# A change to a kernel

A Trainium2 kernel in Tile. Each change is traced through the code before it is run; then its result is given, and at the end why.

## The inputs

From the reference program:

~~~python
D_MODEL = 1024
BATCH = 1
SEQ = 128
DEPTH = 2
DEC_BATCH = 1
DEC_SEQ = 256
PAST_LEN = 128
GRID_W = 64
D_FF = 2816
S5_WIDTH = 512
S5_GROUP = 16
S5_GROUPS = S5_WIDTH // S5_GROUP
S5_STATE = 64
CONV_WIDTH = 256
CONV_K = 31
SG_WIDTH = 256
SG_CHUNK = 128
SG_HEADS = 4
SG_HEAD_DIM = SG_WIDTH // SG_HEADS
N_BRANCH = 3
IN_COLS = S5_WIDTH + 2 * CONV_WIDTH + 2 * SG_WIDTH
N_MOD = 9
EPS = 1e-6
kernel_name = 'hybrid_s5_conv_sgmlp_diffusion_step'
_first_inputs = setup_inputs
_narrow_inputs = setup_inputs
~~~

The reference program's inputs, by name, type and shape:

~~~text
x_prompt: float32 [1, 128, 1024]
x_sample: float32 [1, 256, 1024]
state_ssm: float32 [1, 2, 2, 32, 64, 2]
c: float32 [1, 1024]
c_ctx: float32 [1024]
w_mod: float32 [2, 1024, 9216]
b_mod: float32 [2, 9216]
norm_g: float32 [2, 3, 1024]
ffn_w1: float32 [2, 2, 1024, 5632]
ffn_w2: float32 [2, 2, 2816, 1024]
w_in: float32 [2, 1024, 1536]
w_gate: float32 [2, 1024, 3072]
b_gate: float32 [2, 3072]
s5_a_re: float32 [2, 2, 32, 64]
s5_a_im: float32 [2, 2, 32, 64]
s5_log_dt: float32 [2, 2, 32]
s5_b_re: float32 [2, 2, 32, 64, 16]
s5_b_im: float32 [2, 2, 32, 64, 16]
s5_c_re: float32 [2, 2, 32, 16, 64]
s5_c_im: float32 [2, 2, 32, 16, 64]
s5_d: float32 [2, 512]
s5_w_glu: float32 [2, 512, 512]
w_br_a: float32 [2, 512, 1024]
conv_w: float32 [2, 31, 256]
conv_b: float32 [2, 256]
conv_ln_g: float32 [2, 256]
conv_ln_b: float32 [2, 256]
w_br_b: float32 [2, 256, 1024]
sg_ln_g: float32 [2, 256]
sg_ln_b: float32 [2, 256]
sg_w: float32 [2, 4, 128, 128]
sg_b: float32 [2, 4, 128]
w_br_c: float32 [2, 256, 1024]
w_out: float32 [2, 1024, 1024]
final_g: float32 [1024]
~~~

## The kernel

This version passes the check below. Parts that the changes do not touch are left out, as marked.

~~~python
import math
from collections import deque
from functools import partial
from contextlib import ExitStack, nullcontext
import concourse.bass as bass
import concourse.tile as tile
from concourse import mybir
from concourse._compat import with_exitstack
from concourse.masks import make_identity
F32 = mybir.dt.float32
F32R = mybir.dt.float32r
I32 = mybir.dt.int32
AF = mybir.ActivationFunctionType
ALU = mybir.AluOpType
PSUM = bass.MemoryType.PSUM
DRAM = bass.MemoryType.DRAM
P = 128
DEPTH = 2
D = 1024
KD = D // P
NCTX = 128
NLAT = 256
NT = NCTX + NLAT
NX = NT + 2
SEGS = ((0, 0, NCTX), (1, NCTX, NT))
GRID_W = 64
DFF = 2816
FT = DFF // P
CHUNKS = ((0, 8), (8, 16), (16, 22))
NMOD = 9
EPS = 1e-6
G = 32
H = 16
PS = 64
TC = 8
CC = NCTX // TC
CL = NLAT // TC
NCH = CC + CL
EC = CC + 1
EL = CL + 1
NE = EC + EL
CONV_K = 31
PADW = CONV_K // 2
CW = NT + 3 * PADW
CO = CW - 2 * PADW
WU = 1024
MG = 2048
TWO_PI = 2.0 * math.pi
GELU_A = 0.044715
GELU_S = 2.0 * math.sqrt(2.0 / math.pi)
@with_exitstack
def hybrid_step(ctx: ExitStack, tc: tile.TileContext, I, pos_r, pos_c, y_prompt, y_sample, new_state):
# ... lines 53 to 55 left out
    cst = ctx.enter_context(tc.tile_pool(name="cst", bufs=1))
    wrp = ctx.enter_context(tc.tile_pool(name="wrp", bufs=3))
    whp = ctx.enter_context(tc.tile_pool(name="whp", bufs=3))
    hp = ctx.enter_context(tc.tile_pool(name="hp", bufs=1))
    ap_ = ctx.enter_context(tc.tile_pool(name="ap", bufs=8))
    tp = ctx.enter_context(tc.tile_pool(name="tp", bufs=2))
    mx = ctx.enter_context(tc.tile_pool(name="mx", bufs=1))
    sp = ctx.enter_context(tc.tile_pool(name="sp", bufs=1))
    ps_mm = ctx.enter_context(tc.tile_pool(name="ps_mm", bufs=4, space=PSUM))
    ps_ax = ctx.enter_context(tc.tile_pool(name="ps_ax", bufs=2, space=PSUM))
    ps_tb = ctx.enter_context(tc.tile_pool(name="ps_tb", bufs=2, space=PSUM))
    drm = ctx.enter_context(tc.tile_pool(name="drm", bufs=1, space=DRAM))
    def mm_bank():
        return ps_mm.tile([P, 512], F32, tag="mm", name="mm")
    def ax_bank():
        return ps_ax.tile([P, 512], F32, tag="ax", name="ax")
    def tb_bank():
        return ps_tb.tile([P, 512], F32, tag="tb", name="tb")
    def tmp(name, n=NT):
        if n <= 16:
            return tp.tile([P, n], F32, tag="tiny", name=name, bufs=8)
        return tp.tile([P, n], F32, tag="t", name=name, bufs=11)
    def c4(shape, name):
        return sp.tile(shape, F32, tag="c4", name=name, bufs=5)
    def c3(shape, name):
        return sp.tile(shape, F32, tag="c3", name=name, bufs=5)
    def c2(shape, name):
        return sp.tile(shape, F32, tag="c2", name=name, bufs=7)
    def m6(shape, name, dt=F32):
        return mx.tile(shape, dt, tag="m6", name=name, bufs=4)
    def s1(shape, name):
        return sp.tile(shape, F32, tag="s1", name=name, bufs=7)
    def tt(out, a, b, op, eng=None):
        (eng or dve).tensor_tensor(out, a, b, op=op)
    def mul(out, a, b, eng=None):
        tt(out, a, b, ALU.mult, eng)
    def add(out, a, b, eng=None):
        tt(out, a, b, ALU.add, eng)
    def sub(out, a, b, eng=None):
        tt(out, a, b, ALU.subtract, eng)
    def ts_(out, a, s1, s2=None, op0=ALU.mult, op1=None):
        if s2 is None:
            dve.tensor_scalar(out, a, s1, None, op0=op0)
        else:
            dve.tensor_scalar(out, a, s1, s2, op0=op0, op1=op1)
    def stt(out, a, s, b, op0=ALU.mult, op1=ALU.add):
        dve.scalar_tensor_tensor(out, a, s, b, op0=op0, op1=op1)
    def split(full, hi, lo):
        act.activation(hi, full, AF.Copy)
        sub(lo, full, hi.bitcast(F32))
    ident = cst.tile([P, P], F32, tag="ident", name="ident")
    make_identity(nc, ident)
    ones = cst.tile([P, P], F32, tag="ones", name="ones")
    pool.memset(ones, 1.0)
    eps_t = cst.tile([P, 1], F32, tag="eps", name="eps_t")
    pool.memset(eps_t, EPS)
    def transpose(out, in_, rows):
        pe.transpose(out, in_, ident[:rows, :rows])
    early = {"on": True}
    def ahead():
        return nullcontext() if early["on"] else tc.high_priority()
    def wraw(src, kt, ncol):
        raw = wrp.tile([P, WU], F32, tag="wr", name="wr")
        with ahead():
            nc.sync.dma_start(
                raw[:, : kt * ncol].rearrange("p (k c) -> p k c", c=ncol),
                src.rearrange("(k p) c -> p k c", p=P),
            )
        return raw
    def emit_unit(src):
        kt, ncol = src.shape[0] // P, src.shape[1]
        raw = wraw(src, kt, ncol)
        n = kt * ncol
        hi = whp.tile([P, WU], F32R, tag="wh", name="wh")
        lo = whp.tile([P, WU], F32R, tag="wl", name="wl")
        with ahead():
            split(raw[:, :n], hi[:, :n], lo[:, :n])
        return (
            hi[:, :n].rearrange("p (k c) -> p k c", c=ncol),
            lo[:, :n].rearrange("p (k c) -> p k c", c=ncol),
        )
    LOOK = 2
# ... lines 138 to 140 left out
    def prefetch(i):
        while len(ready) <= min(i, len(seq) - 1):
            ready.append(emit_unit(seq[len(ready)]))
    def next_unit(src):
        i = state["i"]
        state["i"] = i + 1
        assert str(seq[i]) == str(src), (i, seq[i], src)
        prefetch(i + LOOK)
        u = ready[i]
        ready[i] = None
        return u
    def proj_srcs(srcs):
        n = srcs[0].shape[0] // P
        return [s[k0 * P : k1 * P, :] for k0, k1 in kparts(n) for s in srcs]
    def mm3(out, w, x, k, cols, first, last):
        wh, wl = w
        xh, xl = x
        pe.matmul(out, wh[:, k, cols], xh, start=first, stop=False)
        pe.matmul(out, wh[:, k, cols], xl, start=False, stop=False)
        pe.matmul(out, wl[:, k, cols], xh, start=False, stop=last)
        for _ in range(3):
            if small:
                small.popleft()()
    small = deque()
    def flush():
        while small:
            small.popleft()()
    def mcols(m):
        return slice(m * P, (m + 1) * P)
    tracks = []
    def track(gen, rate, start=0):
        tracks.append([gen, rate, -start * rate])
    def tick():
        flush()
        for t in list(tracks):
            t[2] += t[1]
            while t[2] >= 1.0:
                t[2] -= 1.0
                try:
                    next(t[0])
                except StopIteration:
                    tracks.remove(t)
                    break
    def drain():
        for t in tracks:
            for _ in t[0]:
                pass
        tracks.clear()
    def kparts(n):
        return [(k, min(k + 4, n)) for k in range(0, n, 4)]
    def proj(srcs, xs, nt=NT, kfirst=False):
        n = srcs[0].shape[0] // P
        out = [(mm_bank(), mm_bank()) for _ in srcs]
        for k0, k1 in kparts(n):
            for s, o in zip(srcs, out):
                u = next_unit(s[k0 * P : k1 * P, :])
                if kfirst:
                    order = [(k, m) for k in range(k0, k1) for m in range(2)]
                else:
                    order = [(k, m) for m in range(2) for k in range(k0, k1)]
                for k, m in order:
                    mm3(o[m][:, :nt], u, xs[k], k - k0, mcols(m), k == 0, k == n - 1)
                tick()
        return out if len(srcs) > 1 else out[0]
    x = [cst.tile([P, NT], F32, tag=f"x{k}", name=f"x{k}") for k in range(KD)]
    tok = {}
    def load_tokens():
        posr = tmp("posr", 4 * (NLAT // GRID_W)).rearrange("p (k r) -> p k r", k=4)
        posc = tmp("posc", 4 * GRID_W).rearrange("p (k c) -> p k c", k=4)
        raws = []
        for t in range(3):
            raw = c4([P, D], "xraw")
            src = I["x_prompt"][0] if t == 0 else I["x_sample"][0, (t - 1) * P : t * P, :]
            nc.sync.dma_start(raw, src)
            raws.append(raw)
        nc.scalar.dma_start(posr, pos_r)
        nc.scalar.dma_start(posc, pos_c)
        tok["x"] = raws, posr, posc
    def tokens(k):
        raws, posr, posc = tok["x"]
        b = mm_bank()
        for t in range(3):
            transpose(b[:, t * P : (t + 1) * P], raws[t][:, k * P : (k + 1) * P], P)
        act.activation(x[k][:, :NCTX], b[:, :NCTX], AF.Copy)
        xv = x[k][:, NCTX:].rearrange("p (r c) -> p r c", c=GRID_W)
        bv = b[:, NCTX:NT].rearrange("p (r c) -> p r c", c=GRID_W)
        nr = NLAT // GRID_W
        if k < 4:
            pv = posr[:, k, :].unsqueeze(2).to_broadcast([P, nr, GRID_W])
        else:
            pv = posc[:, k - 4, :].unsqueeze(1).to_broadcast([P, nr, GRID_W])
        add(xv, bv, pv)
    pv_t = []
    bm_t = []
    def vector_rows(l, q):
        rows = tmp("rows", P)
        rows2 = tmp("rowsb", P)[:76, :]
        q.dma_start(rows2[0:72, :], I["b_mod"][l].rearrange("(k p) -> k p", p=P))
        q.dma_start(rows2[72:74, :], I["sg_ln_g"][l].rearrange("(k p) -> k p", p=P))
        q.dma_start(rows2[74:76, :], I["sg_ln_b"][l].rearrange("(k p) -> k p", p=P))
        r0 = 0
        for nm, pat in (
            ("norm_g", "i (k p) -> (i k) p"),
            ("b_gate", "(k p) -> k p"),
            ("s5_d", "(k p) -> k p"),
            ("conv_b", "(k p) -> k p"),
            ("conv_ln_g", "(k p) -> k p"),
            ("conv_ln_b", "(k p) -> k p"),
            ("conv_w", "t (k p) -> (t k) p"),
            ("final_g", "(k p) -> k p"),
        ):
            src = (I[nm] if nm == "final_g" else I[nm][l]).rearrange(pat, p=P)
            q.dma_start(rows[r0 : r0 + src.shape[0], :], src)
            r0 += src.shape[0]
        return rows, rows2
    def load_vectors(l, rows, rows2):
        b = ax_bank()
        transpose(b[:, :P], rows, P)
        pv = cst.tile([P, P], F32, tag=f"pv{l}", name=f"pv{l}")
        act.activation(pv, b[:, :P], AF.Copy)
        pv_t.append(pv)
        b = ax_bank()
        transpose(b[:, :76], rows2, 76)
        bm = cst.tile([P, 76], F32, tag=f"bm{l}", name=f"bm{l}")
        act.activation(bm, b[:, :76], AF.Copy)
        bm_t.append(bm)
    def svec(l, i):
        return bm_t[l][:, 72 + i : 73 + i]
    silu_c = cst.tile([P, KD, 32], F32, tag="silu_c", name="silu_c")
    def cond_rows():
        pool.memset(silu_c, 0.0)
        crow = tmp("crow", P)[:16, :]
        nc.scalar.dma_start(crow[0:8, :], I["c_ctx"].rearrange("(k p) -> k p", p=P))
        nc.scalar.dma_start(crow[8:16, :], I["c"][0].rearrange("(k p) -> k p", p=P))
        return crow
    def load_cond(crow):
        b = ax_bank()
        transpose(b[:, :16], crow, 16)
        for s in range(2):
            act.activation(silu_c[:, :, s], b[:, 8 * s : 8 * s + 8], AF.Silu)
    mod_t = [cst.tile([P, 72, 2], F32, tag=f"mod{l}", name=f"mod{l}") for l in range(DEPTH)]
    sc_t = [[cst.tile([P, KD, 2], F32, tag=f"sc{l}{i}", name=f"sc{l}{i}") for i in range(3)] for l in range(DEPTH)]
    gt_t = [[cst.tile([P, KD, 2], F32, tag=f"gt{l}{i}", name=f"gt{l}{i}") for i in range(3)] for l in range(DEPTH)]
    def mod_group(l, q):
        half = isinstance(q, tuple)
        if half:
            c0 = q[1] * 512
            starts = [c0, c0 + 256, D + c0, D + c0 + 256]
            parts = [I["w_mod"][l][:, :MG].rearrange("r (a b c) -> r a b c", a=2, b=2)[:, :, q[1], :]]
        else:
            n = min(MG, NMOD * D - q * MG)
            starts = [q * MG + i * n // 4 for i in range(4)]
            parts = [I["w_mod"][l][:, q * MG + c : q * MG + c + WU] for c in range(0, n, WU)]
        w = WU * len(parts) // 4
        nb = w // P
        def load(k):
            raws = []
            for src in parts:
                raw = c4([P, WU], "modw") if half and k > 3 else m6([P, WU], "modw")
                dst = raw.rearrange("p (a c) -> p a c", a=2) if half else raw
                with ahead():
                    nc.sync.dma_start(dst, src[k * P : (k + 1) * P])
                raws.append(raw)
            return raws
        if half:
            loaded = [load(k) for k in range(KD)]
            yield
        b = ax_bank()
        for k in range(KD):
            raws = loaded[k] if half else load(k)
            for s in range(4):
                i, c = divmod(s * w, WU)
                pe.matmul(
                    b[32 * s : 32 * s + 32, :w],
                    silu_c[:, k, :],
                    raws[i][:, c : c + w],
                    start=(k == 0),
                    stop=(k == KD - 1),
                    skip_group_check=True,
                )
            yield
        ev = sp.tile([P, 512], F32, tag="c2", name="modev", bufs=7)
        act.activation(ev[:, :w], b[:, :w], AF.Copy)
        yield
        b2 = ax_bank()
        for j in range(nb):
            transpose(b2[:, j * P : (j + 1) * P], ev[:, j * P : (j + 1) * P], P)
        src = b2[:, :w].rearrange("p (b s r) -> p b s r", s=4, r=32)
        for s, c0 in enumerate(starts):
            j0 = c0 // P
            bias = bm_t[l][:, j0 : j0 + nb].unsqueeze(2).to_broadcast([P, nb, 2])
            add(mod_t[l][:, j0 : j0 + nb, :], src[:, :, s, 0:2], bias)
    pick = cst.tile([P, 2, 32], F32, tag="pick", name="pick")
    pool.memset(pick, 0.0)
    for s_ in range(2):
        pool.memset(pick[:, s_, s_ : s_ + 1], 1.0)
    def mod_wide(l, c0, n=WU):
        acc = [c4([P, WU], f"macc{s}") for s in range(2)]
        for k in range(KD):
            raw = m6([P, WU], "modw")
            with ahead():
                nc.sync.dma_start(raw, I["w_mod"][l][k * P : (k + 1) * P, c0 : c0 + WU])
            for s in range(2):
                if k == 0:
                    act.activation(acc[s], raw, AF.Copy, scale=silu_c[:, k, s : s + 1])
                else:
                    stt(acc[s], raw, silu_c[:, k, s : s + 1], acc[s])
                yield
        w = WU // 4
        b = ax_bank()
        for s in range(4):
            for i in range(2):
                pe.matmul(
                    b[32 * s : 32 * s + 32, :w],
                    pick[:, i, :],
                    acc[i][:, s * w : (s + 1) * w],
                    start=(i == 0),
                    stop=(i == 1),
                    skip_group_check=True,
                )
        yield
        mod_out(l, b, [c0 + s * w for s in range(4)], w)
        yield
    def mod_out(l, b, starts, w):
        nb = w // P
        ev = sp.tile([P, 512], F32, tag="c2", name="modev", bufs=7)
        act.activation(ev[:, :w], b[:, :w], AF.Copy)
        b2 = ax_bank()
        for j in range(nb):
            transpose(b2[:, j * P : (j + 1) * P], ev[:, j * P : (j + 1) * P], P)
        src = b2[:, :w].rearrange("p (b s r) -> p b s r", s=4, r=32)
        for s, c0 in enumerate(starts):
            j0 = c0 // P
            bias = bm_t[l][:, j0 : j0 + nb].unsqueeze(2).to_broadcast([P, nb, 2])
            add(mod_t[l][:, j0 : j0 + nb, :], src[:, :, s, 0:2], bias)
    def mod_vec(l, i):
        return mod_t[l][:, 8 * i : 8 * i + 8, :]
    def norm_scale(l, i, k0=0, k1=KD):
        g = pv_t[l][:, 8 * i + k0 : 8 * i + k1].unsqueeze(2).to_broadcast([P, k1 - k0, 2])
        stt(sc_t[l][i][:, k0:k1, :], mod_vec(l, 3 * i + 1)[:, k0:k1, :], 1.0, g, op0=ALU.add, op1=ALU.mult)
    def gate_scale(l, i):
        ts_(gt_t[l][i], mod_vec(l, 3 * i + 2), 1.0 if i == 1 else 0.5)
    class Stats:
        def __init__(self):
            self.acc = None
            self.std = tmp("std", 4)
            self.loaded = False
        def on(self, m):
            sq = tmp("sq")
            act.activation(sq, x[m], AF.Square)
            if m == 0:
                self.acc = sq
            elif m < KD - 1:
                nacc = tmp("sqacc") if m == 1 else self.acc
                add(nacc, self.acc, sq)
                self.acc = nacc
            else:
                self.last = sq
            if m == 4 and not self.loaded:
                self.preload(sq)
        def preload(self, t):
            act.activation(self.std[:, 3:4], t[:, 0:1], AF.Sqrt, bias=eps_t)
            self.loaded = True
        def finish(self, b):
            cs = [slice(t * P, (t + 1) * P) for t in range(3)]
            for t in range(3):
                pe.matmul(b[:, t : t + 1], self.acc[:, cs[t]], ones[:, 0:1], start=True, stop=False)
                pe.matmul(b[:, t : t + 1], self.last[:, cs[t]], ones[:, 0:1], start=False, stop=True)
            act.activation(self.std[:, :3], b[:, :3], AF.Sqrt, bias=eps_t, scale=1.0 / D)
            self.rstd = tmp("rstd", 4)
            dve.reciprocal(self.rstd, self.std)
    def diag_rows(cols):
        dg = tmp("diag")
        for t in range(3):
            ts_(dg[:, t * P : (t + 1) * P], ident, cols[:, t : t + 1])
        return dg
    def bcast_diag(dg):
        b = ax_bank()
        pe.matmul(b[:, :NT], ones, dg, start=True, stop=True)
        return b
    class Lead:
        def __init__(self, l, i):
            self.sh = mod_vec(l, 3 * i)
            self.sc = sc_t[l][i]
            self.st = Stats()
            self.xs = []
            self.hs = []
        def raw(self):
            k = len(self.xs)
            hi = ap_.tile([P, NX], F32R, tag="ah", name="xh")
            lo = ap_.tile([P, NX], F32R, tag="al", name="xl")
            dve.tensor_copy(hi[:, NT:], self.sh[:, k, :])
            sub(lo[:, NT:], self.sh[:, k, :], hi[:, NT:].bitcast(F32))
            for s, a, e in SEGS:
                act.activation(hi[:, a:e], x[k][:, a:e], AF.Copy, scale=self.sc[:, k, s : s + 1])
                stt(
                    lo[:, a:e], x[k][:, a:e], self.sc[:, k, s : s + 1], hi[:, a:e].bitcast(F32),
                    op0=ALU.mult, op1=ALU.subtract,
                )
            self.xs.append((hi, lo))
        def steps(self):
            self.st.finish(ax_bank())
            dg = diag_rows(self.st.rstd)
            yield
            b = bcast_diag(dg)
            rb = tmp("rb")
            act.activation(rb, b[:, :NT], AF.Copy)
            self.rb = rb
            yield
            for k in range(KD):
                if k == 4:
                    yield
                t = tmp("nt")
                hi = hp.tile([P, NT], F32R, tag=f"hh{k}", name=f"hh{k}")
                lo = hp.tile([P, NT], F32R, tag=f"hl{k}", name=f"hl{k}")
                mul(t, x[k], rb)
                for s, a, e in SEGS:
                    sc, sh = self.sc[:, k, s : s + 1], self.sh[:, k, s : s + 1]
                    if k % 2:
                        ts_(t[:, a:e], t[:, a:e], sc, sh, op0=ALU.mult, op1=ALU.add)
                    else:
                        act.activation(t[:, a:e], t[:, a:e], AF.Identity, scale=sc, bias=sh)
                split(t, hi, lo)
                self.hs.append((hi, lo))
            yield
        def start(self):
            track(self.steps(), 1.0)
        def proj(self, src):
            return proj([src], self.xs, NX, True)
        def result(self, b):
            t = tmp("ld")
            s = tmp("lds", 2)
            with tc.high_priority():
                mul(t, b[:, :NT], self.rb)
                act.activation(s, b[:, NT:NX], AF.Copy)
            return t, s
    class First:
        def __init__(self):
            self.st = Stats()
            self.hs = []
        def root(self):
            self.st.finish(ax_bank())
            self.dg = diag_rows(self.st.rstd)
        def scale(self):
            b = bcast_diag(self.dg)
            self.xr = []
            for k in range(KD):
                t = ap_.tile([P, NX], F32, tag="al", name="xr")[:, :NT]
                mul(t, b[:, :NT], x[k])
                self.xr.append(t)
        def half(self, k0):
            sh, sc = mod_vec(0, 0), sc_t[0][0]
            def low(k):
                hi, lo = self.hs[k]
                sub(lo, self.xr[k], hi.bitcast(F32))
            for k in range(k0, k0 + 4):
                t = self.xr[k]
                hi = hp.tile([P, NT], F32R, tag=f"hh{k}", name=f"hh{k}")
                lo = hp.tile([P, NT], F32R, tag=f"hl{k}", name=f"hl{k}")
                for s, a, e in SEGS:
                    ts_(t[:, a:e], t[:, a:e], sc[:, k, s : s + 1], sh[:, k, s : s + 1], op0=ALU.mult, op1=ALU.add)
                act.activation(hi, t, AF.Copy)
                self.hs.append((hi, lo))
                if k > k0:
                    low(k - 1)
            low(k0 + 3)
    def residual(l, i, m, b):
        for s, a, e in SEGS:
            stt(x[m][:, a:e], b[:, a:e], gt_t[l][i][:, m, s : s + 1], x[m][:, a:e])
    def a_pair():
        hi = ap_.tile([P, NX], F32R, tag="ah", name="ah")
        lo = ap_.tile([P, NX], F32R, tag="al", name="al")
        return hi[:, :NT], lo[:, :NT]
    def ffn_srcs(l, j):
        w1 = I["ffn_w1"][l, j]
        w2 = I["ffn_w2"][l, j]
        for c0, c1 in CHUNKS:
            for f in range(c0, c1, 2):
                gu = [w1[:, f * P : (f + 2) * P], w1[:, DFF + f * P : DFF + (f + 2) * P]]
                if f == 0 and (l, j) == (0, 0):
                    yield from proj_srcs(gu)
                else:
                    for s in gu:
                        yield from proj_srcs([s])
            for n in range(4):
                yield from proj_srcs([w2[c0 * P : c1 * P, n * 2 * P : (n + 1) * 2 * P]])
    def ffn(l, j, i, ld, nxt, first=False):
        w1 = I["ffn_w1"][l, j]
        w2 = I["ffn_w2"][l, j]
        lead = 0 if first else 4
        if lead:
            ld.start()
        for ci, (c0, c1) in enumerate(CHUNKS):
            acts = []
            for f in range(c0, c1, 2):
                gu = [w1[:, f * P : (f + 2) * P], w1[:, DFF + f * P : DFF + (f + 2) * P]]
                sg = []
                av = []
                if f == 0 and first:
                    bg, bu = proj(gu, ld.hs, NT, True)
                else:
                    bg = ld.proj(gu[0]) if f < lead else proj([gu[0]], ld.hs)
                    bu = None
                for m in range(2):
                    if f < lead:
                        t, sh = ld.result(bg[m])
                        for s, a, e in SEGS:
                            act.activation(t[:, a:e], t[:, a:e], AF.Silu, bias=sh[:, s : s + 1])
                    else:
                        t = tmp("sg")
                        act.activation(t, bg[m][:, :NT], AF.Silu)
                    sg.append(t)
                if bu is None:
                    bu = ld.proj(gu[1]) if f == 0 else proj([gu[1]], ld.hs, kfirst=f == 2)
                for m in range(2):
                    if f < lead - 2:
                        t, sh = ld.result(bu[m])
                        for s, a, e in SEGS:
                            stt(t[:, a:e], t[:, a:e], sh[:, s : s + 1], sg[m][:, a:e], op0=ALU.add, op1=ALU.mult)
                    else:
                        t = tmp("av")
                        mul(t, bu[m][:, :NT], sg[m])
                    av.append(t)
                for m in range(2):
                    hl = a_pair()
                    split(av[m], *hl)
                    acts.append(hl)
            last = ci == len(CHUNKS) - 1
            final = isinstance(nxt, Final)
            for n in range(4):
                if final and last and n == 2:
                    track(nxt.steps(), 1.0)
                bs = proj([w2[c0 * P : c1 * P, n * 2 * P : (n + 1) * 2 * P]], acts)
                if last and n == 2 and not final:
                    drain()
                for m in range(2):
                    residual(l, i, 2 * n + m, bs[m])
                    if last:
                        nxt.st.on(2 * n + m)
                        if n >= 2 or final:
                            nxt.raw()
        if not final:
            while len(nxt.xs) < KD:
                nxt.raw()
    ms_d = [drm.tile([P, G, 2, P], F32, tag=f"ms{l}", name=f"ms{l}") for l in range(DEPTH)]
    my_d = [drm.tile([P, G, 2, P], F32, tag=f"my{l}", name=f"my{l}") for l in range(DEPTH)]
    k_d = [drm.tile([G, H, 15, H], F32, tag=f"kd{l}", name=f"kd{l}") for l in range(DEPTH)]
    mi_d = [drm.tile([P, G, P], F32, tag=f"mi{l}", name=f"mi{l}") for l in range(DEPTH)]
    rot_d = [drm.tile([P, 4, 2, G // 4, NE], F32, tag=f"rot{l}", name=f"rot{l}") for l in range(DEPTH)]
    rho_d = [drm.tile([P, 4, G // 4, NE], F32, tag=f"rhod{l}", name=f"rhod{l}") for l in range(DEPTH)]
    px_d = [drm.tile([P, 2, 2, TC, G], F32, tag=f"px{l}", name=f"px{l}") for l in range(DEPTH)]
    NG = DEPTH * G
    rho = cst.tile([P, NG], F32, tag="rho", name="rho")
    q_t = cst.tile([P, 2, NG], F32, tag="q_t", name="q_t")
    e8 = cst.tile([P, 2, NG], F32, tag="e8", name="e8")
    LO, HI = slice(0, PS), slice(PS, P)
    def cmul(o_r, o_i, a, b, shape, alloc):
        t1 = alloc(shape, "cm1")
        t2 = alloc(shape, "cm2")
        mul(t1, a[0], b[0])
        mul(t2, a[1], b[1])
        sub(o_r, t1, t2)
        t3 = alloc(shape, "cm1")
        t4 = alloc(shape, "cm2")
        mul(t3, a[0], b[1])
        mul(t4, a[1], b[0])
        add(o_i, t3, t4)
    LN2 = math.log(2.0)
    MAGIC = 12582912.0
# ... lines 610 to 625 left out
    def s5_params_in():
        q = nc.gpsimd
        raw = c2([NG, 3, 2, PS], "s5raw")
        ldt = tmp("s5ldt", 2)[:NG, :]
        for l in range(DEPTH):
            r = slice(l * G, (l + 1) * G)
            q.dma_start(raw[r, 0], I["s5_a_re"][l].rearrange("d g p -> g d p"))
            q.dma_start(raw[r, 1], I["s5_a_im"][l].rearrange("d g p -> g d p"))
            q.dma_start(ldt[r, :], I["s5_log_dt"][l].rearrange("d g -> g d"))
        return raw, ldt
    def s5_params():
        q = nc.gpsimd
        raw, ldt = s5_params_in()
        yield
        yield
        dt = tmp("s5dt", 2)[:NG, :]
        sc = tmp("s5sc", 8)[:NG, :]
        exp_(dt, ldt, sc.rearrange("p (i n) -> p i n", i=4))
        dve.tensor_copy(raw[:, 2], dt.unsqueeze(2).to_broadcast([NG, 2, PS]))
        b = tb_bank()
        for i in range(3):
            transpose(b[:, i * NG : (i + 1) * NG], raw[:, i].rearrange("r d p -> r (d p)"), NG)
        a3 = s1([P, 3, NG], "a3")
        act.activation(a3.rearrange("p i n -> p (i n)"), b[:, : 3 * NG], AF.Copy)
# ... lines 650 to 668 left out
        def horner(acc, cf):
            ts_(acc, y, cf[0], cf[1], op0=ALU.mult, op1=ALU.add)
            for c_ in cf[2:]:
                mul(acc, acc, y)
                ts_(acc, acc, c_, op0=ALU.add)
# ... lines 674 to 752 left out
    GB = 8
    GS = 4
# ... lines 755 to 762 left out
        def load_bc(gb):
            gs = slice(gb * GB, (gb + 1) * GB)
            braw = s1([P, 2, GB, H], "braw")
            for i, nm in enumerate(("s5_b_re", "s5_b_im")):
                for d in range(2):
                    q.dma_start(braw[d * PS : (d + 1) * PS, i], I[nm][l, d, gs].rearrange("g p h -> p g h"))
            cr = s1([P, 2, 2, PS], "cr")
            for i, nm in enumerate(("s5_c_re", "s5_c_im")):
                for d in range(2):
                    q.dma_start(cr[:, i, d, :], I[nm][l, d, gs].rearrange("g h p -> (g h) p"))
            return braw, cr
# ... lines 774 to 804 left out
                def pexp(tab, i):
                    v = tab[:, i, :, g0 + s0 : g0 + s0 + GS]
                    return v.rearrange("p n g -> p g n").unsqueeze(3).to_broadcast(sh)
                def vec(v):
                    return v[:, s0 : s0 + GS, :H].unsqueeze(2).to_broadcast(sh)
# ... lines 810 to 885 left out
    def gelu_sig(t, src):
        act.activation(t, src, AF.Square, scale=math.sqrt(GELU_A))
        stt(t, t, 1.0, src, op0=ALU.add, op1=ALU.mult)
        act.activation(t, t, AF.Sigmoid, scale=GELU_S)
    def cols(w, c0):
        return w[:, c0 : c0 + 2 * P]
    def jc(v):
        return v.rearrange("p (j c) -> p j c", j=TC)
    LAST = [
# ... lines 895 to 897 left out
    def mixer_srcs(l):
        w_in, w_gate = I["w_in"][l], I["w_gate"][l]
        for c0 in (0, 256, 1024, 1280, 768, 512):
            yield from proj_srcs([cols(w_in, c0)])
        for n in range(4):
            yield from proj_srcs([cols(w_gate, 2 * D + n * 2 * P)])
# ... lines 904 to 911 left out
    def mixer(l, ld, nxt):
# ... lines 913 to 916 left out
        gq = nc.gpsimd
        tq = nc.sync
        srow = s1([P, 2, PS, 2], "srow")[:G]
        gq.dma_start(srow, I["state_ssm"][0, l].rearrange("d g p r -> g d p r"))
        h0 = s1([P, 2, G], "h0")
        zd = drm.tile([G, H, TC, NCH], F32, tag=f"z_d{l}", name="z_d")
        yd = drm.tile([NT, G * H], F32, tag=f"y_d{l}", name="y_d")
# ... lines 924 to 939 left out
        U = m6([P, G, NCH], "U")
# ... lines 941 to 946 left out
        def fl(v):
            return v.rearrange("p g e -> p (g e)")
        def load_to(q):
            d = st5[q]
            d["rot"] = c3([P, 2, GB, NE], "m_rot")
            tq.dma_start(d["rot"], rot_d[l][:, q])
            d["rh"] = c2([P, GB, NE], "m_rho")
            tq.dma_start(d["rh"], rho_d[l][:, q])
            d["ms"] = []
            for s in range(2):
                t = c4([P, GS, 2, P], "m_ms")
                tq.dma_start(t, ms_d[l][:, q * GB + s * GS : q * GB + (s + 1) * GS])
                d["ms"].append(t)
        def state_in():
            b = tb_bank()
            for i in range(2):
                transpose(b[:, i * G : (i + 1) * G], srow[:, :, :, i].rearrange("g d p -> g (d p)"), G)
            act.activation(h0.rearrange("p r g -> p (r g)"), b[:, : 2 * G], AF.Copy)
        def to_state(q):
            d = st5[q]
            gs = slice(q * GB, (q + 1) * GB)
            XS = c3([P, 2, GB, NE], "m_xs")
# ... lines 969 to 971 left out
            def product(i, g, b):
                pe.matmul(
                    b[:, g * NCH : (g + 1) * NCH],
                    d["ms"][g // GS][:, g % GS, i, :],
                    U[:, q * GB + g, :],
                    start=True,
                    stop=True,
                )
            def take(i, b):
                bv = b[:, : GB * NCH].rearrange("p (g c) -> p g c", c=NCH)
                act.activation(XS[LO, i, :, 1:EC], bv[LO, :, :CC], AF.Copy)
                act.activation(XS[LO, i, :, EC + 1 :], bv[LO, :, CC:], AF.Copy)
                act.activation(XS[HI, i, :, 1:EC], bv[HI, :, CC - 1 :: -1], AF.Copy)
                act.activation(XS[HI, i, :, EC + 1 :], bv[HI, :, NCH - 1 : CC - 1 : -1], AF.Copy)
# ... lines 986 to 1024 left out
        def load_from(q):
            d = st5[q]
            d["my"] = []
            for s in range(2):
                t = c4([P, GS, 2, P], "m_my")
                tq.dma_start(t, my_d[l][:, q * GB + s * GS : q * GB + (s + 1) * GS])
                d["my"].append(t)
            d["mi"] = c4([P, GB, P], "m_mi")
            tq.dma_start(d["mi"], mi_d[l][:, q * GB : (q + 1) * GB])
# ... lines 1034 to 1051 left out
            def take():
                ysb = c2([P, TC, 4, H], "m_ysb")
                bv = b.rearrange("p (g i h) -> p i g h", g=4, h=H)
                yv = yd.rearrange("(c i) f -> c i f", i=TC)
                for half in range(2):
                    r = slice(64 * half, 64 * half + NCH)
                    act.activation(ysb[r], bv[r], AF.Copy)
                    f0 = q * P + 64 * half
                    bq.dma_start(yv[:, :, f0 : f0 + 64], ysb[r].rearrange("c i g h -> c i (g h)"))
                d["yt"] = c2([P, 3, P], "m_yt")
                gq.dma_start(d["yt"], yd[:, q * P : (q + 1) * P].rearrange("(t p) f -> p t f", p=P))
# ... lines 1063 to 1079 left out
        def ctx_states():
            b = tb_bank()
            for i in range(2):
                transpose(b[:G, i * P : (i + 1) * P], fin[:, i, :], P)
            frow = s1([P, 2, PS, 2], "frow")[:G]
            for i in range(2):
                act.activation(
                    frow[:, :, :, i], b[:G, i * P : (i + 1) * P].rearrange("g (d p) -> g d p", d=2), AF.Copy
                )
            gq.dma_start(new_state[0, l].rearrange("d g p r -> g d p r"), frow)
        sg = {}
        def sg_prep():
            sg["w"] = c2([P, 4, P], "sgw")
            gq.dma_start(sg["w"], I["sg_w"][l].rearrange("h q k -> q h k"))
            sg["b"] = s1([P, 2, P], "sgb")
            for h in range(4):
                gq.dma_start(
                    sg["b"][(h % 2) * 64 : (h % 2) * 64 + 64, h // 2, :], I["sg_b"][l, h].partition_broadcast(64)
                )
        def sg_weights():
            b = tb_bank()
            for h in range(4):
                transpose(b[:, h * P : (h + 1) * P], sg["w"][:, h, :], P)
            sg["wt"] = c2([P, 4, P], "sgt")
            act.activation(sg["wt"].rearrange("p h q -> p (h q)"), b, AF.Copy)
# ... lines 1105 to 1117 left out
        def sg_gelu():
            v = sg["v"]
            sg["g"] = c3([P, 3 * 2 * P], "vga")
            gelu_sig(sg["g"], v.rearrange("p t c -> p (t c)"))
# ... lines 1122 to 1141 left out
        def sg_u(part):
            if part == 0:
                for m in range(2):
                    g_ = tmp("ga")
                    gelu_sig(g_, us[m])
                    sg[m] = g_
            else:
                for m in range(2):
                    mul(us[m], us[m], sg[m])
# ... lines 1151 to 1184 left out
        def conv_taps(j0, j1):
            for j in range(j0, j1):
                for m, pad in enumerate(pads):
                    w = pv[:, 58 + 2 * j + m : 59 + 2 * j + m]
                    if j == 0:
                        acc = tmp("cacc", CO)
                        ts_(acc, pad[:, 0:CO], w, pv[:, 52 + m : 53 + m], op0=ALU.mult, op1=ALU.add)
                        cv.append(acc)
                    else:
                        stt(cv[m], pad[:, j : j + CO], w, cv[m])
        cst_ = {}
        def conv_mean():
            b = ax_bank()
            cst_["b"] = b
            for m in range(2):
                pe.matmul(b[:, :CO], ones, cv[m], start=(m == 0), stop=(m == 1))
        def conv_center():
            cst_["sq"] = []
            for m in range(2):
                stt(cv[m], cst_["b"][:, :CO], -1.0 / 256, cv[m])
                s = tmp("csq", CO)
                act.activation(s, cv[m], AF.Square)
                cst_["sq"].append(s)
        TOK = (0, NCTX + PADW, NCTX + PADW + P)
        def conv_var():
            b = ax_bank()
            for t in range(3):
                c = slice(TOK[t], TOK[t] + P)
                for m in range(2):
                    pe.matmul(b[:, t : t + 1], cst_["sq"][m][:, c], ones[:, 0:1], start=(m == 0), stop=(m == 1))
            sd = tmp("csd", 3)
            act.activation(sd, b[:, :3], AF.Sqrt, bias=eps_t, scale=1.0 / 256)
            rs = tmp("crs", 3)
            dve.reciprocal(rs, sd)
            cst_["dg"] = diag_rows(rs)
        def conv_bcast():
            cst_["rb"] = bcast_diag(cst_["dg"])
        def conv_scale():
            cst_["cn"] = []
            for m in range(2):
                cn = tmp("cn")
                for a, c0, n in ((0, 0, NCTX), (NCTX, NCTX + PADW, NLAT)):
                    mul(cn[:, a : a + n], cst_["rb"][:, a : a + n], cv[m][:, c0 : c0 + n])
                act.activation(cn, cn, AF.Identity, scale=pv[:, 54 + m : 55 + m], bias=pv[:, 56 + m : 57 + m])
                s = tmp("cs")
                act.activation(s, cn, AF.Sigmoid)
                cst_["cn"].append((cn, s))
        def conv_out():
            ybt = m6([P, 4, NT], "yb", F32R)
            for m, (cn, s) in enumerate(cst_["cn"]):
                mul(cn, cn, s)
                hl = ybt[:, 2 * m], ybt[:, 2 * m + 1]
                split(cn, *hl)
                ybs.append(hl)
# ... lines 1239 to 1285 left out
        state_in()
        track(side(), 1.0)
        bu = ld.proj(cols(w_in, 1024))
        for m in range(2):
# ... lines 1290 to 1300 left out
                    o = b3[t][:, : 2 * P]
                    pe.matmul(o, hh_[:, c], wh[:, k - k0, :], start=(k == 0), stop=False)
                    pe.matmul(o, hl_[:, c], wh[:, k - k0, :], start=False, stop=False)
                    pe.matmul(o, hh_[:, c], wl[:, k - k0, :], start=False, stop=(k == KD - 1))
            tick()
        v = c3([P, 3, 2 * P], "v")
        sg["v"] = v
        for t in range(3):
            act.activation(v[:, t, :], b3[t][:, : 2 * P], AF.Copy)
        bb2 = proj([cols(w_in, 768)], hs)
        sig = []
        for m in range(2):
            pad = tmp("pad", CW)
            pool.memset(pad, 0.0)
            pads.append(pad)
            s = tmp("csg")
            act.activation(s, bb2[m][:, :NT], AF.Sigmoid)
            sig.append(s)
        ba = proj([cols(w_in, 512)], hs)
        for m in range(2):
            pad = pads[m]
            c0 = 2 * PADW + NCTX
            mul(pad[:, PADW : PADW + NCTX], ba[m][:, :NCTX], sig[m][:, :NCTX])
            mul(pad[:, c0 : c0 + NLAT], ba[m][:, NCTX:NT], sig[m][:, NCTX:])
        def gate(br, n):
            bs = proj([cols(w_gate, br * D + n * 2 * P)], hs)
            out = []
            for m in range(2):
                i = br * KD + 2 * n + m
                out.append((bs[m][:, :NT], pv[:, 24 + i : 25 + i]))
            return out
        acc = [None] * KD
        for n in range(4):
            gts = []
            for src, bias in gate(2, n):
                gt = tmp("gt")
                act.activation(gt, src, AF.Sigmoid, bias=bias)
                gts.append(gt)
            bs = proj([cols(I["w_br_c"][l], n * 2 * P)], ycs)
            for m in range(2):
                i = 2 * n + m
                acc[i] = ap_.tile([P, NT], F32, tag="ah" if i < 4 else "al", name="acc")
                mul(acc[i], bs[m][:, :NT], gts[m])
        gbs = []
        for n in range(4):
            if n % 2 == 0:
                gbt = m6([P, 4, NT], "gate_b")
            for m, (src, bias) in enumerate(gate(1, n)):
                gt = gbt[:, 2 * (n % 2) + m]
                act.activation(gt, src, AF.Sigmoid, bias=bias)
                gbs.append(gt)
        terms = [2] * KD
        merged = [None] * KD
        def merge(m, bank, g):
            mul(g, bank, g)
            add(acc[m], acc[m], g)
            terms[m] -= 1
            if terms[m] == 0:
                hi = hp.tile([P, NT], F32R, tag=f"hh{m}", name=f"hh{m}")
                lo = hp.tile([P, NT], F32R, tag=f"hl{m}", name=f"hl{m}")
                split(acc[m], hi, lo)
                merged[m] = hi, lo
        gts = []
        yfs = []
        for op, n in LAST:
            if op == "gate":
                banks = gate(0, n)
                for bank, bias in banks:
                    gt = tmp("gt")
                    act.activation(gt, bank, AF.Sigmoid, bias=bias)
                    gts.append(gt)
            elif op == "glu":
                bs = proj([cols(I["s5_w_glu"][l], n * 2 * P)], yas)
                for m in range(2):
                    s = tmp("cs")
                    act.activation(s, bs[m][:, :NT], AF.Sigmoid)
                    y = ygs[2 * n + m]
                    mul(y, y, s)
                    hl = a_pair()
                    split(y, *hl)
                    yfs.append(hl)
            else:
                bs = proj([cols(I["w_br_" + op][l], n * 2 * P)], yfs if op == "a" else ybs)
                for m in range(2):
                    i = 2 * n + m
                    merge(i, bs[m][:, :NT], gts[i] if op == "a" else gbs[i])
        drain()
        for n in range(4):
            bs = proj([cols(I["w_out"][l], n * 2 * P)], merged)
            for m in range(2):
                residual(l, 1, 2 * n + m, bs[m])
                nxt.st.on(2 * n + m)
                nxt.raw()
    def mod_all(l, qs, after):
        for q in qs:
            yield from mod_group(l, q)
            after(l, q)
    def mod_wides(l, qs, after):
        for q in qs:
            for c0 in range(q * MG, min((q + 1) * MG, NMOD * D), WU):
                yield from mod_wide(l, c0)
            after(l, q)
    def after_mod(l, q):
        if isinstance(q, tuple):
            norm_scale(l, 0, 4 * q[1], 4 * q[1] + 4)
        elif q == 0:
            norm_scale(l, 0)
        elif q == 1:
            gate_scale(l, 0)
        elif q == 2:
            norm_scale(l, 1)
            gate_scale(l, 1)
        elif q == 3:
            norm_scale(l, 2)
        else:
            gate_scale(l, 2)
    def tables(l):
        if l == 0:
            yield from s5_params()
        yield from s5_rotations(l)
        yield from s5_tables(l)
    for l in range(DEPTH):
        seq += list(ffn_srcs(l, 0)) + list(mixer_srcs(l)) + list(ffn_srcs(l, 1))
    class Final:
        def __init__(self):
            self.st = Stats()
            self.xo = []
        def raw(self):
            k = len(self.xo)
            t = hp.tile([P, NT], F32, tag=f"hh{k}", name=f"xo{k}")
            ts_(t, x[k], pv_t[0][:, 120 + k : 121 + k])
            self.xo.append(t)
        def turn(self, ks, banks):
            for t, b in enumerate(banks):
                for k in ks:
                    transpose(b[:, (k % 4) * P : (k % 4 + 1) * P], self.xo[k][:, t * P : (t + 1) * P], P)
        def steps(self):
            yield
            self.lo = [ax_bank(), ax_bank(), tb_bank()]
            self.turn(range(4), self.lo)
            yield
            self.hi = [tb_bank(), mm_bank(), mm_bank()]
            yield
            self.turn((4, 5), self.hi)
            yield
        def out(self):
            self.st.finish(mm_bank())
            self.turn((6, 7), self.hi)
            for t in range(3):
                o = wrp.tile([P, D], F32, tag="wr", name=f"yo{t}")
                r = self.st.rstd[:, t : t + 1]
                ts_(o[:, :512], self.lo[t], r)
                act.activation(o[:, 512:], self.hi[t], AF.Copy, scale=r)
                dst = y_prompt[0] if t == 0 else y_sample[0, (t - 1) * P : t * P, :]
                (nc.sync if t != 1 else nc.scalar).dma_start(dst, o)
    crow = cond_rows()
    load_tokens()
    rows0 = vector_rows(0, nc.gpsimd)
    ld = First()
    mods = mod_all(0, [(0, 0)], after_mod)
    with tc.manual_schedule(engines={mybir.EngineType.Activation, mybir.EngineType.DVE}):
        load_cond(crow)
        ld.st.preload(ones)
        for k in range(KD):
            tokens(k)
            if k:
                ld.st.on(k - 1)
        ld.st.on(KD - 1)
        for k in range(4):
            next(mods)
        ld.root()
        load_vectors(0, *rows0)
        for k in range(2):
            next(mods)
        ld.scale()
        for _ in mods:
            pass
        prefetch(0)
        ld.half(0)
        prefetch(1)
    rest = mod_all(0, [(0, 1)], after_mod)
    next(rest)
    def second_half():
        yield from rest
        ld.half(4)
        early["on"] = False
        yield
    def other_vectors():
        rows1 = vector_rows(1, nc.gpsimd)
        yield
        load_vectors(1, *rows1)
        yield
    track(second_half(), 6.0)
    track(other_vectors(), 0.25, 8)
    for l in range(DEPTH):
        if l == 0:
            track(mod_all(0, [1], after_mod), 0.6)
            track(mod_all(0, [2, 3], after_mod), 0.4, 17)
            track(tables(0), 0.82, 4)
        else:
            track(mod_wides(1, [3, 4], after_mod), 1.0, 4)
        nxt = Lead(l, 1)
        ffn(l, 0, 0, ld, nxt, l == 0)
        ld, nxt = nxt, Lead(l, 2)
        mixer(l, ld, nxt)
        if l == 0:
            track(mod_all(0, [4], after_mod), 0.7)
            track(mod_all(1, [0, 1, 2], after_mod), 0.5, 14)
            track(tables(1), 0.75, 4)
        ld, nxt = nxt, Lead(l + 1, 0) if l + 1 < DEPTH else Final()
        ffn(l, 1, 2, ld, nxt)
        ld = nxt
    ld.out()
_INS = [
    "x_prompt", "x_sample", "state_ssm", "c", "c_ctx", "w_mod", "b_mod", "norm_g", "ffn_w1", "ffn_w2",
    "w_in", "w_gate", "b_gate", "s5_a_re", "s5_a_im", "s5_log_dt", "s5_b_re", "s5_b_im", "s5_c_re", "s5_c_im",
    "s5_d", "s5_w_glu", "w_br_a", "conv_w", "conv_b", "conv_ln_g", "conv_ln_b", "w_br_b",
    "sg_ln_g", "sg_ln_b", "sg_w", "sg_b", "w_br_c", "w_out", "final_g",
]
_OUTS = [
    ((1, NCTX, D), "float32"),
    ((1, NLAT, D), "float32"),
    ((1, DEPTH, 2, G, PS, 2), "float32"),
]
def _positions():
    import numpy as np
    quarter = D // 4
    omega = (1.0 / (np.float32(10000.0) ** (np.arange(quarter, dtype=np.float32) / np.float32(quarter)))).astype(
        np.float32
    )
    def emb(n):
        ang = np.arange(n, dtype=np.float32)[:, None] * omega[None, :]
        e = np.concatenate([np.sin(ang), np.cos(ang)], axis=-1).astype(np.float32)
        return np.ascontiguousarray(e.T.reshape(4, P, n).transpose(1, 0, 2))
    return emb(NLAT // GRID_W), emb(GRID_W)
def kernel(**inputs):
    import numpy as _np
    import concourse.bacc as _bacc
    import concourse.tile as _tile
    from concourse import mybir as _mybir
    from concourse.bass_utils import run_bass_kernel_spmd as _run
    nc = _bacc.Bacc("TRN2", target_bir_lowering=False, num_devices=1)
    arrays, ins, pos, args = {}, {}, [], []
    for name in _INS:
        a = _np.ascontiguousarray(inputs[name])
        arrays[f"in_{name}_dram"] = a
        ins[name] = nc.dram_tensor(
            f"in_{name}_dram", a.shape, _mybir.dt.from_np(a.dtype), kind="ExternalInput"
        ).ap()
    for name, a in zip(("pos_r", "pos_c"), _positions()):
        arrays[f"in_{name}_dram"] = a
        pos.append(nc.dram_tensor(f"in_{name}_dram", a.shape, F32, kind="ExternalInput").ap())
    for i, (shape, dtype) in enumerate(_OUTS):
        dt = _mybir.dt.from_np(_np.dtype(dtype))
        args.append(nc.dram_tensor(f"out_{i}_dram", shape, dt, kind="ExternalOutput").ap())
    with _tile.TileContext(nc) as tc:
        hybrid_step(tc, ins, *pos, *args)
    r = _run(nc, [arrays], core_ids=[0])
    return tuple(r.results[0][f"out_{i}_dram"] for i in range(len(_OUTS)))
~~~

## The check

Each version is built for the chip and then run in the instruction-level simulator with its race detector on. The run must end, and the outputs must be finite and agree with the reference within bounds. A version can fail by a data race, a semaphore race, a deadlock, NaN or inf, wrong values, a read of memory that it has not written, or a refusal by the build. The simulator fills memory that was never written with NaN and refuses most reads of bytes that still belong to an earlier tile. Tile gives a tile its slot at its first write; tiles of one tag take their slots in the order in which the code first writes them, while other ready work may be reordered; a deadlock over slots is found when the kernel is built.

## Change 1, to the kernel above

~~~diff
--- before.py
+++ after.py
@@ -338,8 +338,7 @@
         acc = [c4([P, WU], f"macc{s}") for s in range(2)]
         for k in range(KD):
             raw = m6([P, WU], "modw")
-            with ahead():
-                nc.sync.dma_start(raw, I["w_mod"][l][k * P : (k + 1) * P, c0 : c0 + WU])
+            nc.sync.dma_start(raw, I["w_mod"][l][k * P : (k + 1) * P, c0 : c0 + WU])
             for s in range(2):
                 if k == 0:
                     act.activation(acc[s], raw, AF.Copy, scale=silu_c[:, k, s : s + 1])
@@ -1498,15 +1497,14 @@
             track(mod_all(0, [2, 3], after_mod), 0.4, 17)
             track(tables(0), 0.82, 4)
         else:
-            track(mod_wides(1, [3, 4], after_mod), 1.0, 4)
+            track(tables(1), 0.75, 6);track(mod_all(1, [3, 4], after_mod), 0.6, 0)
         nxt = Lead(l, 1)
         ffn(l, 0, 0, ld, nxt, l == 0)
         ld, nxt = nxt, Lead(l, 2)
         mixer(l, ld, nxt)
         if l == 0:
-            track(mod_all(0, [4], after_mod), 0.7)
-            track(mod_all(1, [0, 1, 2], after_mod), 0.5, 14)
-            track(tables(1), 0.75, 4)
+            track(mod_wides(0, [4], after_mod), 0.5)
+            track(mod_all(1, [0], after_mod), 0.6, 14);track(mod_wides(1, [1, 2], after_mod), 1.2, 4)
         ld, nxt = nxt, Lead(l + 1, 0) if l + 1 < DEPTH else Final()
         ffn(l, 1, 2, ld, nxt)
         ld = nxt
~~~

### Trace

1. The diff, hunk by hunk.
 - `mod_wide`: the w_mod load into `raw` (tag "m6", 4 slots) loses `with ahead()`. Same queue `nc.sync`, same bytes.
 - Layer 1, before `ffn(1, 0, ...)`: `mod_wides(1, [3, 4])` at 1.0 becomes `tables(1)` at 0.75 start 6, then `mod_all(1, [3, 4])` at 0.6.
 - Layer 0, before `ffn(0, 1, ...)`: `mod_all(0, [4])` at 0.7 becomes `mod_wides(0, [4])` at 0.5; `mod_all(1, [0, 1, 2])` splits into `mod_all(1, [0])` at 0.6 start 14 and `mod_wides(1, [1, 2])` at 1.2 start 4; `tables(1)` leaves. Tags touched by the `mod_all` and `mod_wides` tracks: m6, c4, c2, ax; tiles `mod_t`, `sc_t`, `gt_t`.

2. First hunk. `ahead()` yields either `nullcontext()` or `tc.high_priority()`, so only scheduling preference goes. The producer of `raw` and its readers (`act.activation(acc[s], raw, ...)`, `stt`) are unchanged, and Tile derives their waits from the accesses. Closed.

3. Layer 1 hunk. Does `tables(1)` finish before the mixer of layer 1 reads `rot_d[1]`, `ms_d[1]` and the rest? Those readers lie in `mixer(1, ...)`. In `ffn(1, 0, 0, ...)`, `nxt` is a `Lead`, so `if last and n == 2 and not final: drain()` runs every remaining track first. The bodies of `s5_rotations` and `s5_tables` are left out, so their interleaving with m6, c4 and ax is not judged. Program order of table writes before mixer reads closes by that drain.

4. Same hunk, `mod_all(1, [3, 4])`: it writes `sc_t[1][2]` and `gt_t[1][2]`, plus the shift of index 6. First readers are `Lead(1, 2).raw` at the end of mixer 1 and `ffn(1, 1, 2, ...)`, both after the same drain. Closed.

5. Layer 0 hunk, layer-1 vectors. q=0 gives `sc_t[1][0]`, read by `Lead(1, 0).raw`, first called with n=2 of the last chunk, after the drain. q=1 gives `gt_t[1][0]` and q=2 gives `sc_t[1][1]`, `gt_t[1][1]`, read in layer 1. All come after the drain in `ffn(0, 1, ...)`. Closed on order.

6. Slots with two `mod_wide` generators live: each holds two c4 accumulators, four of five. A live `mod_group` holds one ax bank over its k loop; a `mod_wide` takes the second, and `mod_out` evacuates it into `ev` before `b2` is written, which frees it. The printed code shows no cycle here.

7. `mod_wides(0, [4])`: who writes `gt_t[0][2]`, and when? `after_mod(0, 4)` takes the `else` branch, `gate_scale(l, 2)`, the sole writer of `gt_t[0][2]`; it reads `mod_vec(0, 8)`, columns 64 to 71. q=4 covers `range(8192, min(10240, 9216), 1024)`, one trip. `mod_wide` yields after each s: 8 x 2 = 16, then one after the `pick` matmuls and one after `mod_out`: 18 yields. `after(l, q)` therefore runs on the 19th `next`. At rate 0.5 with start 0, that is tick 38.

8. When is `gt_t[0][2]` first read? In `ffn(0, 1, 2, ...)` chunk (0, 8), f = 0, 2, 4, 6 each project two sources of 8 k-tiles. `kparts(8)` has 2 parts, and `proj` ticks once per part: 2 x 2 x 4 = 16 ticks. Then w2 n=0 has 8 k-tiles, 2 more ticks, 18 in total. After that comes `residual(l, i, 2 * n + m, bs[m])`, in every chunk, not only the last: `stt(x[m], b, gt_t[l][i][:, m, s : s + 1], x[m])` with l=0, i=2.

9. Can anything finish the track sooner? At tick 18 the generator has had 9 `next` calls, about k=4 of the accumulation. The only `drain()` of this ffn sits under `last and n == 2`, much later; mixer 0's drain ran before these tracks existed. The `Lead.steps` track does not touch it.

10. Check of the old rate: `mod_group` with q=4 yields 8 times in k and once after `ev`, so `after` runs on the 10th `next`; 0.7 x 15 = 10.5, tick 15, before 18. This agrees with the passing version and confirms the count.

11. Consequence: the `residual` instructions for m=0, 1 and several following are traced reading `gt_t[0][2]` ahead of its first write. Dependencies follow code order, so the later write cannot supply this read. The tile is in `cst` under its own tag "gt02", with no earlier writer. The operand bytes are unwritten.

12. Weighing. The unordered-looking changes of steps 2 to 6 close on printed lines. The missing producer of step 8 is certain on every schedule and is met in layer 0, before any layer 1 table is used. The forecast is a read of a tile never written, caught as such before a NaN reaches an output.

Verdict before the run: it reads memory that it has not written, or goes out of bounds (chance of passing: 3 in 100).

### Result

The version read memory that it had not written, or went out of bounds.

~~~text
RuntimeError: Attempt to read data for sbuf tensor gt02_120 (id: 28) accessed memory that's uninitialized
~~~

## Trying a fix

Steps 7 and 8 of the trace found this fault. The message's `gt02` is `gt_t[0][2]`, whose sole writer comes on the 19th `next`, tick 38 at rate 0.5, while `residual` reads it after tick 18. The rate must reach 19/18, above 1.05.

~~~diff
--- before.py
+++ after.py
@@ -1504,5 +1504,5 @@
         mixer(l, ld, nxt)
         if l == 0:
-            track(mod_wides(0, [4], after_mod), 0.5)
+            track(mod_wides(0, [4], after_mod), 1.2)
             track(mod_all(1, [0], after_mod), 0.6, 14);track(mod_wides(1, [1, 2], after_mod), 1.2, 4)
         ld, nxt = nxt, Lead(l + 1, 0) if l + 1 < DEPTH else Final()
~~~

At 1.2 the track has 19.2 credits by tick 16, so `gate_scale(0, 2)` precedes the first `residual` by two ticks, with a margin of 0.2 against rounding. Two `mod_wide` generators hold four of five c4 slots. `mod_all(1, [0])` first steps at tick 16, later in the track list, so three users of ax never overlap there. The left-out table code beside `mod_all(1, [3, 4])` remains the main risk. Chance of passing: 85 in 100.

The patched version passed the check.

The run confirms the order: at 1.2 the write of the tile comes at tick 16, two ticks before its first reader. The patch cures the fault and keeps every track of the change. It gives up the slow spread of `mod_wides(0, [4], after_mod)` at 0.5. The printed code shows no second fault, but the table bodies are left out. The other hunks passed only together, so none is proven alone, and the patched version was not run on a chip.

## Why change 1 failed

Tile keeps dependencies in code order, so a write that the code makes after a read cannot serve it. The reads follow ticks 18, 20, 22 and 24: all eight `m` of the first chunk precede the write. At 0.7 `mod_all(0, [4], after_mod)` wrote at tick 15, which protected them.

A chip would be harmed: by the code, leftover SBUF bytes would scale the first chunk's contribution to `x`. Not run.

The trace in hindsight. Steps 7 and 8 decided it: tick 38 for the write against tick 18 for the first read. Recounted, both hold, as do the nine calls by tick 18 in step 9 and tick 15 in step 10.

Step 11's "several following" comes to all eight `m` of the first chunk. Step 6 weighs one `mod_wide` beside a `mod_group` for the two ax banks, although two `mod_wide` tracks are live. Its conclusion holds, but it needs a count: at 0.5 the first `mod_wide` track takes its bank at tick 34, and `mod_all(1, [0])` has ended by tick 31, so no more than two tracks hold a bank at once. Step 3 left the table bodies unjudged. The patched version passed with `tables(1)` where the change put it.

To carry over. When a generator driven by ticks is swapped or its rate changed, count the `next` calls up to the callback that writes a tile (one more than the yields before it), divide by the rate, add the start, and compare with the ticks before that tile's first reader. A later `drain()` protects only the readers that come after it.
